# Two-layer trunk: gated linear recurrence, sliding-window attention and squared-ReLU MLPs

A Trainium2 kernel in Tile, and a series of changes to it. Each change is traced through the code, then its result is given.

The kernel keeps activations transposed, as 8 tiles of 128 channels by 1032 tokens, and runs most projections on TensorE as three F32R passes over high and low parts, in chunks of `CH` = 344 columns. ScalarE makes the high parts and evaluates the activation functions, VectorE makes the low parts and most sums, and GpSimd and the DMA queues move spills and accumulate most of the MLP output in DRAM. Each MLP forms 2x2 block products with 7 multiplications per pair, listed in `PROG`, whose weight operands `PairWeights` builds a few steps ahead in a pool of 12 `W` slots. Small tiles of tag `S` come from a pool that `swap_small` replaces between phases, and PSUM from pools that `swap_banks` replaces. Tile dependencies order readers and writers, and `tc.issue_after` adds issue-order edges on single engines.

## The inputs

The reference program's inputs, by name, type and shape:

~~~text
x_prompt: float32 [1, 1024, 1024]
x_sample: float32 [8, 1, 1024]
state_rglru_h: float32 [1, 8, 1024]
state_rglru_conv: float32 [1, 8, 3, 1024]
cache_swa_k: float32 [1, 8, 128, 4, 64]
cache_swa_v: float32 [1, 8, 128, 4, 64]
norm_mix_g: float32 [2, 1024]
norm_mlp_g: float32 [2, 1024]
lru_w_in: float32 [1, 1024, 2048]
lru_conv_w: float32 [1, 4, 1024]
lru_conv_b: float32 [1, 1024]
lru_w_a: float32 [1, 4, 256, 256]
lru_b_a: float32 [1, 1024]
lru_w_x: float32 [1, 4, 256, 256]
lru_b_x: float32 [1, 1024]
lru_lambda: float32 [1, 1024]
lru_w_out: float32 [1, 1024, 1024]
attn_w_qkv: float32 [1, 1024, 1536]
attn_q_norm: float32 [1, 64]
attn_k_norm: float32 [1, 64]
attn_sinks: float32 [1, 16]
attn_w_out: float32 [1, 1024, 1024]
mlp_w_up: float32 [2, 1024, 4096]
mlp_w_down: float32 [2, 4096, 1024]
~~~

## The kernel

This version passes the check below. Parts that the changes do not touch are left out, as marked.

~~~python
import math
from contextlib import ExitStack
import numpy as np
import concourse.bass as bass
import concourse.tile as tile
from concourse import mybir
from concourse._compat import with_exitstack
F32 = mybir.dt.float32
F32R = mybir.dt.float32r
AF = mybir.ActivationFunctionType
ALU = mybir.AluOpType
PSUM = bass.MemoryType.PSUM
P = 128
D = 1024
M8 = D // P
SEQ = 1024
NS = 8
T = SEQ + NS
CH = T // 3
NCH = 3
DFF = 4096
NB = SEQ // P
HALF = T // 2
NCK = 5
NSP = [14, 15]
CHUNKS = [[range(3 * c, min(3 * c + 3, 14)) for c in range(NCK)],
          [[14, 0, 1]] + [range(3 * c - 1, 3 * c + 2) for c in range(1, NCK)]]
KEPT = [None, 14]
RQ = 2 * P * 3
QT = T // 4
NPAIR = DFF // (2 * P)
EPS = 1e-6
MASKED = 256.0 * 1e30
SLOPES = [2.0 ** (-8.0 * (h + 1) / 16.0) for h in range(16)]
HEAD_PERM = [((2 * (t // 4) + u) * 4 + t % 4) for t in range(8) for u in range(2)]
VEC = {}
_off = 0
for _n, _w in (
    ("g_mix0", 8), ("g_mlp0", 8), ("g_mix1", 8), ("g_mlp1", 8),
    ("cw0", 8), ("cw1", 8), ("cw2", 8), ("cw3", 8), ("cb", 8),
# ... lines 41 to 45 left out
NVEC = _off
C_DIST, C_ID, C_BLK = 0, 256, 384
NCONST = 512
LRU = [(s[0], int(s[1])) for s in (
    "c1 c0 x4 g0 c2 c3 r0 c4 x5 s0 g1 c5 r1 x7 x6 s1 g2 r2 s2 c7 o5 c6 o0 o1 o3 g3 r3 s3 o6 o2 o4 o7").split()]
@with_exitstack
def trunk(ctx: ExitStack, tc: tile.TileContext, I, O):
    nc = tc.nc
    pe, act, dve, pool, sp = nc.tensor, nc.scalar, nc.vector, nc.gpsimd, nc.sync
    cp = ctx.enter_context(tc.tile_pool(name="cp", bufs=1))
    ap = ctx.enter_context(tc.tile_pool(name="ap", bufs=33))
    wp = ctx.enter_context(tc.tile_pool(name="wp", bufs=12))
    rp = ctx.enter_context(tc.tile_pool(name="rp", bufs=2))
    small = {}
    open_small = ctx.enter_context(ExitStack())
    psum = {}
    open_banks = ctx.enter_context(ExitStack())
    rs = {}
    def swap_banks(name):
        open_banks.close()
        psum["pool"] = open_banks.enter_context(tc.tile_pool(name=name, bufs=8, space=PSUM, reuse_waits="tile"))
    swap_banks("p0")
    def swap_small(name, bufs):
        open_small.close()
        small["kind"] = name[0]
        small["pool"] = open_small.enter_context(tc.tile_pool(name=name, bufs=bufs, reuse_waits="tile"))
    swap_small("s0", 9)
    cnt = [0]
    def nm(s):
        cnt[0] += 1
        return f"{s}{cnt[0]}"
    def A(s="a"):
        return ap.tile([P, T], F32, tag="A", name=nm(s))
    def W(s="w"):
        return wp.tile([P, T], F32, tag="W", name=nm(s))
    def S(s="s"):
        return small["pool"].tile([P, CH], F32, tag="S", name=nm(s))
    BANKS = {"N": 1, "P": 3, "S": 2, "T": 1, "O": 1}
    ring = ["P", "P", "P", "S", "S", "T", "O"]
    turn = [0]
    def B(tag=None):
        if tag is None:
            tag = ring[turn[0] % len(ring)]
            turn[0] += 1
        return psum["pool"].tile([P, 512], F32, tag=tag, bufs=BANKS[tag], name=nm("b" + tag))
    def DB(tag):
        return psum["pool"].tile([P, 1024], F32, tag="D" + tag, bufs=2 if tag == "G" else 1, name=nm("bD"))
    def quarters(x):
        return x.rearrange("p (b c) -> p b c", b=2)
    def inner(d):
        return quarters(d)[:, :, 0:QT]
    def r_(x):
        return x.bitcast(F32R)
    def cs(c):
        return slice(c * CH, (c + 1) * CH)
    con = cp.tile([P, NCONST], F32, name="con")
    ones = cp.tile([P, P], F32, name="ones")
    pool.memset(ones, 1.0 / D)
    vec = cp.tile([P, NVEC], F32, name="vec")
    aux = cp.tile([P, CH], F32, name="aux")
# ... lines 106 to 109 left out
    def V(n, m=0):
        o, _ = VEC[n]
        return vec[:, o + m:o + m + 1]
    def VV(n):
        o, w = VEC[n]
        return vec[:, o:o + w]
    eps = V("eps")
    raws = []
    def fetch(n):
        while len(raws) < min(n, len(units)):
            name, j, src, _ = units[len(raws)]
            direct = name[:2] != "dn" or j < 2
            if not direct and small["kind"] != "q":
                break
            if not direct:
                raws.append(small["pool"].tile([P, RQ], F32, tag="Q", name=nm("raw")))
            elif name[:2] == "ds" and j >= 2:
                raws.append(A("raw"))
            else:
                raws.append(rp.tile([P, D], F32, tag="R", name=nm("raw")))
            with ExitStack() as s:
                if name[:2] == "ds":
                    s.enter_context(tc.issue_after(last[("ds" if j else "dn") + name[2:]]))
                if name in ("k", "q") and j == 0:
                    s.enter_context(tc.issue_after(last["ds0"]))
                ins = sp.dma_start(raws[-1][:, 0:src.shape[1]], src).ins
                if j == 34 or name[:2] == "ds":
                    last[name] = ins
    def split_unit(raw, alloc, eng, parts=1):
        hi, lo = alloc("wh"), alloc("wl")
        for q in range(parts):
            sl = slice(q * D // parts, (q + 1) * D // parts)
            act.copy(r_(hi[:, sl]), raw[:, sl])
            eng.tensor_tensor(r_(lo[:, sl]), raw[:, sl], hi[:, sl], ALU.subtract)
        return hi, lo
    units = []
    loaded = {}
    def add_units(name, src, n, alloc=lambda j: W):
        for j in range(n):
            units.append((name, j, src[j], alloc(j)))
# ... lines 150 to 169 left out
    def ensure(k):
        while nloaded[0] <= min(k, len(units) - 1):
            n, j, _, alloc = units[nloaded[0]]
            fetch(nloaded[0] + (4 if n[:2] == "dn" else 2))
            if alloc is None:
                loaded[(n, j)] = raws[nloaded[0]]
            else:
                loaded[(n, j)] = split_unit(raws[nloaded[0]], alloc, dve, 2 if nloaded[0] < 4 else 1)
            nloaded[0] += 1
    def unit(n, j, ahead=2):
        k = index[(n, j)]
        for _ in range(ahead):
            if k + 1 < len(units) and units[k + 1][3] is not None:
                k += 1
        ensure(k)
        return loaded.pop((n, j))
    def passes(w, x):
        (wh, wl), (xh, xl) = w, x
        return ((wh, xh), (wh, xl), (wl, xh))
    def mm_steps(outs, w, xs, chunks, col=lambda k: k * P, ks=None):
        nk = len(xs)
        for k in ks or range(nk):
            for a, (wt, xt) in enumerate(passes(w if isinstance(w, tuple) else w[k], xs[k])):
                for o, c in zip(outs, chunks):
                    last["mm"] = pe.matmul(o, lhsT=r_(wt[:, col(k):col(k) + P]), rhs=r_(xt[:, cs(c)]),
                                           start=(k == 0 and a == 0), stop=(k == nk - 1 and a == 2)).ins
            yield
    def run(steps):
        for _ in steps:
            pass
    def mm_group(*args, **kw):
        run(mm_steps(*args, **kw))
    def banks3(tag=None):
        return [B(tag)[:, :CH] for _ in range(NCH)]
    def proj(w, xs, **kw):
        for c in range(NCH):
            o = B()[:, :CH]
            mm_group([o], w, xs, [c], **kw)
            yield c, o
    last = {}
    def proj_many(ws, xs, evac):
        for c in range(NCH):
            for i, w in enumerate(ws):
                o = B()[:, :CH]
                mm_group([o], w, xs, [c])
                evac(i, c, o)
    def split_act_dve(hi, lo, src, sl, eng=dve):
        act.copy(r_(hi[:, sl]), src)
        eng.tensor_tensor(r_(lo[:, sl]), src, hi[:, sl], ALU.subtract)
    def block_sums(ps, s, w):
        hi, lo = S("shi"), S("slo")
        act.copy(r_(hi), s)
        dve.tensor_tensor(r_(lo), s, hi, ALU.subtract)
        pe.matmul(ps, lhsT=r_(w), rhs=r_(hi), start=True, stop=False)
        pe.matmul(ps, lhsT=r_(w), rhs=r_(lo), start=False, stop=True)
    class SumSq:
        def __init__(self, eng=dve):
            self.eng = eng
            self.parts = []
        def add(self, x, m):
            s = S("sq")
            act.activation(s, x, AF.Square)
            if m in (0, M8 - 1) or (m == M8 // 2 and self.eng is not dve):
                self.parts.append(s)
            else:
                eng = self.eng if m < M8 // 2 else dve
                eng.tensor_tensor(self.parts[-1], self.parts[-1], s, ALU.add)
        def total(self, ps):
            s = self.parts[0]
            for x in self.parts[1:]:
                dve.tensor_tensor(s, s, x, ALU.add)
            block_sums(ps, s, ones)
    def rstd_m2(ps, out=None):
        r0, q = S("r0"), S("q")
        act.activation(q, ps, AF.Ln, bias=eps)
        act.activation(r0, q, AF.Exp, scale=-0.5)
        last["rstd"] = act.activation(q, r0, AF.Square).ins
        dve.scalar_tensor_tensor(q, ps, eps, q, ALU.add, ALU.mult)
        out = r0 if out is None else out
        dve.scalar_tensor_tensor(out, q, -3.0, r0, ALU.add, ALU.mult)
        return out
    def token_factors(ssq, out=None):
        ps = B("N")[:, :CH]
        with tc.high_priority():
            ssq.total(ps)
            return rstd_m2(ps, out)
    def norm_chunk(ssq, xs, gname, hs, c, engs=(dve, dve)):
        r = token_factors(ssq)
        for m in range(M8):
            t = S("t")
            dve.scalar_tensor_tensor(t, xs[m][:, cs(c)], V(gname, m), r, ALU.mult, ALU.mult)
            split_act_dve(hs[m][0], hs[m][1], t, cs(c), engs[m % 2])
    def pin_tables():
        tc.keep_in_program_order(act.preload_act_table_set("natural_log_exp_and_others"))
    def down_steps(w, srcs, xs, gname, hs, before=None, after=None, col=lambda m, k: k * P, early=0):
        for c in range(NCH):
            ssq = SumSq() if gname else None
            held = []
# ... lines 268 to 310 left out
    def factors(stat, ps):
        ssq, out = stat
        ssq.total(ps[:, :CH])
        rstd_m2(ps[:, :CH], out)
    def out_proj(name, srcs, xsrc, gname, r, spill, **kw):
        xs, ws = [], []
        def need(n):
            while len(ws) < n:
                m = len(ws)
                ws.append(unit(name, m, 0))
                xs.append(A("x"))
                sp.dma_start(xs[m], xsrc[m])
        rs["tok"] = xs
        return xs, need, entry_steps(lambda m: ws[m], srcs, xs, gname, r, spill, **kw)
    H0, H1 = slice(0, HALF), slice(HALF, T)
    def op_of(src, alloc, n):
        t = alloc("op")
        act.copy(r_(t[:, 0:n]), src)
        dve.tensor_tensor(r_(t[:, n:2 * n]), src, t[:, 0:n], ALU.subtract)
        return t[:, 0:n], t[:, n:2 * n]
    def op_at(hi, lo):
        act.copy(r_(hi), lo)
        dve.tensor_tensor(r_(lo), lo, hi, ALU.subtract)
        return hi, lo
    class TokenOps:
        def __init__(self, xs):
            self.pairs = [(xs[2 * j], xs[2 * j + 1]) for j in range(4)]
            self.ops = {n: [] for n in ("B11", "B21", "T3", "T2", "T1", "T4", "B22")}
        def make(self, name, js=range(4)):
            for j in js:
                self.ops[name].append(getattr(self, name)(*self.pairs[j], j))
        def early(self, m):
            j = m // 2
            if m < 4:
                self.make("B11", [m])
            if m >= 6:
                self.make("B21", (2 * m - 12, 2 * m - 11))
            e, o = self.pairs[j]
            if m % 2 == 0:
                dve.tensor_tensor(e[:, H0], e[:, H1], e[:, H0], ALU.subtract)
            else:
                dve.tensor_tensor(e[:, H1], o[:, H1], e[:, H1], ALU.subtract)
        def B11(self, e, o, j):
            return op_of(e[:, H0], A, HALF)
        def B21(self, e, o, j):
            return op_of(o[:, H0], A, HALF)
        def B22(self, e, o, j):
            return op_of(o[:, H1], A, HALF)
        def T3(self, e, o, j):
            return op_of(e[:, H1], A, HALF)
        def T2(self, e, o, j):
            dve.tensor_tensor(e[:, H1], o[:, H1], e[:, H0], ALU.subtract)
            return op_of(e[:, H1], A, HALF)
        def T1(self, e, o, j):
            return op_of(e[:, H0], A if j else W, HALF)
        def T4(self, e, o, j):
            dve.tensor_tensor(o[:, H0], o[:, H0], e[:, H1], ALU.subtract)
            return op_of(o[:, H0], A, HALF)
    BY = {1: ("A11", "B11"), 2: ("A12", "B21"), 3: ("S4", "B22"), 4: ("A22", "T4"),
          5: ("S1", "T1"), 6: ("S2", "T2"), 7: ("S3", "T3")}
    LOOK = 4
    ORDER = (1, 2, 6, 7, 5, 4, 3)
    SOON = (8, 9, 10, 11, 12, 13, 15)
    PROG = [("up", q, i) for q in (0, 1) for i in (1, 2)] + [("up", q, i) for i in (3, 7, 6, 5, 4) for q in (0, 1)]
    PROG += [("up", q, i) for q in range(2, NPAIR) for i in ORDER]
    NUP = len(PROG)
    PROG += [("dn", b, i) for b in range(4 * NCK) for i in ORDER]
    SUMS = {"S1": ("A21", "A22", ALU.add), "S2": ("S1", "A11", ALU.subtract),
            "S3": ("A11", "A21", ALU.subtract), "S4": ("A12", "S2", ALU.subtract)}
    class PairWeights:
        def __init__(self, layer):
            self.layer = layer
            self.builds = []
            for key in dict.fromkeys((kind, q) for kind, q, _ in PROG):
                names = ["A11", "A12", "+S1", "+S2", "+S3", "S2", "+S4", "A22", "S3", "S1", "S4"]
                if key in (("up", 0), ("up", 1)):
                    names = ["A11", "A12", "+S1", "+S2", "+S3", "+S4", "A22", "S4", "S3", "S2", "S1"]
                self.builds += [(key, n) for n in names]
            self.src = {}
            self.ops = {}
            self.n = 0
        def source(self, key, name):
            kind, q = key
            if key not in self.src:
                n = f"{kind}{self.layer}"
                ensure(index[n, 2 * q + 1])
                x, y = loaded.pop((n, 2 * q)), loaded.pop((n, 2 * q + 1))
                w = P * (4 if kind == "up" else len(CHUNKS[self.layer][q // 4]))
                self.src[key] = {"A21": x[:, 0:w], "A11": x[:, w:2 * w], "A12": y[:, 0:w], "A22": y[:, w:2 * w], "w": w}
            src = self.src[key]
            if name not in src:
                w = src["w"]
                x, y, op = SUMS[name]
                x, y = self.source(key, x), self.source(key, y)
                if name in ("S1", "S3"):
                    src[name, 1] = W("ws")
                src[name] = src[("S1" if name in ("S1", "S2") else "S3"), 1][:, slice(w, 2 * w) if name in ("S2", "S4") else slice(0, w)]
                dve.tensor_tensor(src[name], x, y, op)
            return src[name]
        def build(self, upto):
            while self.n < min(upto, len(self.builds)):
                key, name = self.builds[self.n]
                if name[0] == "+":
                    self.source(key, name[1:])
                else:
                    x = self.source(key, name)
                    self.ops[key, name] = op_of(x, W, self.src[key]["w"])
                self.n += 1
        def take(self, n):
            kind, q, i = PROG[n]
            k = (kind, q), BY[i][0]
            self.build(self.builds.index(k) + 1)
            return self.ops.pop(k)
        def look(self, n):
            kind, q, i = PROG[n]
            if n < 2 * len(ORDER):
                upto = self.builds.index(((kind, q), BY[i][0])) + 1 + LOOK
            else:
                upto = self.builds.index(((kind, q), "A11")) + SOON[ORDER.index(i)]
            self.build(upto)
    def product(d, first, w, xs):
        n = len(xs)
        for j, (xh, xl) in enumerate(xs):
            for a, (wt, xt) in enumerate(((w[0], xh), (w[0], xl), (w[1], xh))):
                for b in range(2):
                    pe.matmul(d[:, 512 * b:512 * b + QT], lhsT=r_(wt[:, j * P:j * P + P]),
                              rhs=r_(xt[:, QT * b:QT * b + QT]),
                              start=first and j == 0 and a == 0, stop=j == n - 1 and a == 2,
                              skip_group_check=not first)
    def ahead_of_up(tok, pw, m):
        if 1 <= m <= 3:
            pw.build((0, 2, 7, 11)[m])
        tok.early(m)
    def load(src, n):
        t = A("tl")
        pool.dma_start(t[:, n:2 * n], src)
        return t[:, 0:n], t[:, n:2 * n]
    PLACE = {n: slice(k * HALF, (k + 1) * HALF) for k, n in enumerate(("B11", "T3", "B21", "B22", "T1", "T2", "T4"))}
    class Ahead:
        def __init__(self, layer):
            self.sums = hsum[layer]
            self.chunks = CHUNKS[layer]
            self.left = {c: [(BY[i][1], p) for i in ORDER for p in ks if p != KEPT[layer]] for c, ks in enumerate(self.chunks)}
            self.count = {c: len(x) for c, x in self.left.items()}
            self.ops = {c: {n: [] for n in PLACE} for c in range(NCK)}
            self.raw = []
        def fetch(self, c, upto, step):
            done = self.count[c] - len(self.left[c])
            for _ in range(max(0, min(upto - done, len(self.left[c])))):
                name, p = self.left[c].pop(0)
                self.raw.append((step, c, name, load(self.sums[p][:, PLACE[name]], HALF)))
        def split(self, step):
            with tc.issue_after(last["copy"]):
                while self.raw and self.raw[0][0] <= step - 4:
                    _, c, name, t = self.raw.pop(0)
                    self.ops[c][name].append(op_at(*t))
    def sums_of(e, o, to):
        t = small["pool"].tile([P, T], F32, tag="U", name=nm("ts"))
        def put(k, x):
            act.dma_start(to[:, k * HALF:k * HALF + x.shape[1]], x)
# ... lines 471 to 481 left out
    def sums_kept(e, o, ops):
        t = small["pool"].tile([P, T], F32, tag="U", name=nm("ts"))
        def put(name, src):
            ops[name].append(op_of(src, A, HALF))
# ... lines 486 to 501 left out
    def mlp_products(layer, tok, pw, r, spill, acc, gnext, after):
        ahead = Ahead(layer)
        nsp, rest = NSP[layer], 2 * (NPAIR - NSP[layer])
        hs, raw = [], []
        xs = xd
        xs[:] = [None] * M8
        st, stores = {}, []
        def last_tile(k):
            lo, hi = A("hdl"), A("hdh")
            pool.dma_start(lo, hid[layer][k])
            return hi, lo
        for n, (kind, q, i) in enumerate(PROG):
            up = kind == "up"
            w, x = BY[i]
            if up and n in (1, 3, 5, 7, 9):
                tok.make(("B22", "T3", "T2", "T1", "T4")[n // 2])
            if n == 6:
                factors(rs.pop("late"), DB("Y"))
                swap_small(f"u{layer}", 3)
            if (kind, q, i) == ("up", nsp, 5 if nsp < NPAIR - 1 else 7):
                swap_small(f"q{layer}", 4)
                if nsp == NPAIR - 1:
                    fetch(len(raws) + 2)
            wt = pw.take(n)
            first = up and q < 2
            if i == 1:
                st[q] = {2: DB("X" if first and q == 1 else "Y"), "g": DB("G"), "e": A("he"), "o": A("ho")}
            z = st[q]
            alone = i in (1, 2, 7) or (i == 3 and first)
            if alone and i in (3, 7):
                z[i] = DB("Y" if first and q == 0 else "X")
            d = z["g"] if i in (1, 5, 6) else z[7] if i == 4 else z.get(i, z["g"])
            product(d, alone, wt, (tok if up else ahead).ops[x] if up else ahead.ops[q // 4][x])
            e, o, g = z["e"], z["o"], inner(z["g"])
            e0, e1, o0, o1 = [quarters(t[:, h]) for t in (e, o) for h in (H0, H1)]
            if i in (1, 6, 5) or i == 3:
                t, f = {1: (e0, g), 6: (o0, g), 5: (o1, g), 3: (e1, inner(d))}[i]
                with tc.high_priority():
                    last["copy"] = act.copy(t, f).ins
            if i == 2:
                dve.tensor_tensor(e0, inner(d), e0, ALU.add)
            elif i == 5:
                dve.tensor_tensor(o1, inner(z[7]), o1, ALU.add)
                if 3 in z:
                    dve.tensor_tensor(e1, g, e1, ALU.add)
            elif i == 4:
                dve.tensor_tensor(o0, inner(d), o0, ALU.add)
            ready = {4: "o", 3: "" if alone else "e", 5: "e" if 3 in z else ""}.get(i, "")
            if ready and up:
                t = z[ready]
                dve.scalar_tensor_tensor(t, t, 0.0, r, ALU.min, ALU.mult)
                act.activation(t, t, AF.Square)
                if q >= nsp:
                    act.dma_start(hid[layer][2 * (q - nsp) + (ready == "o")], t)
            elif ready:
                m, t = 2 * (q % 4) + (ready == "o"), z[ready]
                if q < 4 * NCK - 4:
                    pool.dma_start(acc[m], t, accum_op=ALU.add)
                else:
                    pool.dma_start(t, acc[m], accum_op=ALU.add)
                    xs[m] = t
            if i == (4 if 3 in z else 3):
                if up and q == KEPT[layer]:
                    stores.append(sums_kept(e, o, ahead.ops[0]))
                elif up and q < nsp:
                    stores.append(sums_of(e, o, hsum[layer][q]))
                del st[q]
            pw.look(n)
            for g in stores:
                next(g, None)
            if up and q == NPAIR - 1:
                k = ORDER.index(i)
                ahead.fetch(0, (3 if KEPT[layer] is None else 2) * (k + 1), n)
                ahead.split(n)
            elif not up:
                c, k = q // 4, 7 * (q % 4) + ORDER.index(i)
                ahead.split(n)
                if c + 1 < NCK:
# ... lines 580 to 592 left out
    def attention(hs):
        qg = cp.tile([P, 1], F32, name="qg")
        kg = cp.tile([P, 1], F32, name="kg")
        nsink = cp.tile([P, 16], F32, name="nsink")
        nsink_row = cp.tile([P, 1], F32, name="nsink_row")
# ... lines 598 to 605 left out
        den = [cp.tile([P, 4], F32, name=f"den{i}") for i in range(4)]
        def take_out(o):
            s, x = S("sq"), S("x")
            act.activation(s, o, AF.Square)
            act.copy(x, o)
            return s, x
        def qk_norm(sx, gcol):
            s, x = sx
            st = B("N")[:, :CH]
            pe.matmul(st, lhsT=blk, rhs=s, start=True, stop=True)
            r = rstd_m2(st)
            dve.scalar_tensor_tensor(x, x, gcol, r, ALU.mult, ALU.mult)
            return x
        kst = {}
        qs = {}
        lower, upper = slice(0, P // 2), slice(P // 2, P)
        def parts(x):
            hi = S("hi")
            act.copy(r_(hi), x)
            dve.tensor_tensor(r_(x), x, hi, ALU.subtract)
            return hi, x
# ... lines 627 to 671 left out
        def vblk(b, p):
            h = b // 4
            o = (b % 4) * 256 + p * P
            return [x[:, o:o + P] for x in v_tiles[h]]
        def v_proj():
            w = [unit("v", 0, 1), unit("v", 1, 1)]
            def mms(o, sl):
                n = 0
                for k in range(M8):
                    wh, wl = w[k // 4]
                    xh, xl = hs[k]
                    ws = slice((k % 4) * 256, (k % 4) * 256 + 256)
                    for xt, wt in ((xh, wh), (xh, wl), (xl, wh)):
                        pe.matmul(o, lhsT=r_(xt[:, sl]), rhs=r_(wt[:, ws]), start=(n == 0), stop=(n == 3 * M8 - 1))
                        n += 1
# ... lines 687 to 709 left out
        STEPS = [(t, b) for t in range(6) for b in range(NB)]
        STEPS += [(t, b) for t, lo, up in ((6, 0, 4), (7, 0, 4), (6, 4, 8), (7, 4, 8)) for b in range(lo, up)]
        J7 = STEPS.index((7, 3)) + 2
        osm = aux[:, 2 * P:2 * P + 8 * NS].rearrange("p (t n) -> p t n", t=8)
        live = {}
        def heads(t):
            p, i = divmod(t, 4)
            return [(2 * p + u) * 4 + i for u in range(2)]
        def bias_of(t):
            for u, hd in enumerate(heads(t)):
                o = (t % 2) * 512 + u * 256
                pool.tensor_scalar(bias2[:, o:o + 256], distM, -SLOPES[hd], 0.0, ALU.mult, ALU.add)
        def stage_a(j):
            t, b = STEPS[j]
            p, i = divmod(t, 4)
            if b == 0:
                bias_of(t)
            se, dn, s = ses[j % 4], den[j % 4], B("S")
            hd = heads(t)
            pool.tensor_copy(se[:, :, 256], nsink[:, hd[0]:hd[1] + 1:4])
            k0 = max(b - 1, 0) * P
            n = P if b == 0 else 2 * P
            for u in range(2):
                for a, y in enumerate(kst[p][u]):
                    pe.matmul(s[:, u * 256:u * 256 + 256], lhsT=r_(qs[t][u][:, b * P:b * P + P]), rhs=r_(y[:, k0:k0 + 256]),
                              start=(a == 0), stop=(a == 1))
            for u in range(2):
                o = (t % 2) * 512 + u * 256 + 256
                dve.tensor_tensor_reduce(
                    se[:, u, 256 - n:256], s[:, u * 256:u * 256 + n], bias2[:, o - n:o],
                    scale=-1.0, scalar=nsink[:, hd[u]:hd[u] + 1], op0=ALU.add, op1=ALU.min, accum_out=dn[:, u:u + 1])
                act.activation(se[:, u, 256 - n:257], se[:, u, 256 - n:257], AF.Exp, scale=-1.0,
                               bias=dn[:, u:u + 1], accum_out=dn[:, 2 + u:3 + u])
            dve.reciprocal(dn[:, 2:4], dn[:, 2:4])
            for u in range(2):
                e = se[:, u, 256 - n:256]
                pool.tensor_scalar(e, e, dn[:, 2 + u:3 + u], 0.0, ALU.mult, ALU.add)
        def stage_b(j):
            b = STEPS[j][1]
            se, pt = ses[j % 4], B("T")
            first = 1 if b == 0 else 0
            for h in range(first, 2):
                for u in range(2):
                    pe.transpose(pt[:, h * 256 + u * P:h * 256 + u * P + P], se[:, u, h * P:h * P + P], ident)
            pw = W("pt")
            hi, lo = pw[:, 0:512], pw[:, 512:1024]
            d = slice(256 * first, 512)
            act.copy(r_(hi[:, d]), pt[:, d])
            dve.tensor_tensor(r_(lo[:, d]), pt[:, d], hi[:, d], ALU.subtract)
            live["pt", j] = (hi, lo)
        def stage_c(j):
            t, b = STEPS[j]
            p = t // 4
            if b == 0 and t < 6:
                outs[t] = A("o")
            if b % 2 == 0:
# ... lines 766 to 808 left out
        def samples():
# ... lines 810 to 823 left out
            dd = cp.tile([P, 2], F32, name="dd")
# ... lines 825 to 852 left out
        def filler():
            for t in range(1, 8):
                if t == 4:
                    yield from proj_steps(("k", 1), unit("k", 1, 1), lambda *a: k_evac(1, *a))
                yield from proj_steps(("q", t), unit("q", t, 1 if t < 7 else 0), lambda *a, t=t: q_evac(t, *a))
        def split_o(t, sl):
            if t not in ohl:
                ohl[t] = (A("oh"), A("ol"))
            split_act_dve(ohl[t][0], ohl[t][1], outs[t][:, sl], sl)
# ... lines 862 to 875 left out
        def take(n):
            for _ in range(n):
                next(fill, None)
        NJ = 8 * NB
# ... lines 880 to 885 left out
        for j in range(NJ):
# ... lines 887 to 906 left out
            if j == J0 + 5:
                srcs = [ohl[t] for t in range(8)]
                r1 = A("rt")
                rs["r1"] = r1
                xs, need, fill = out_proj("wo1", srcs, spill, "g_mlp1", r1, spill1, before=between, after=ahead(1), early=EK)
        take(32 - took)
        stage_c(NJ - 1)
        for t in range(6):
            with tc.issue_after(last["o"]):
                split_o(t, slice(CH, SEQ))
        for _ in fill:
            for s in side:
# ... lines 919 to 922 left out
    for _ in range(9):
        pe.matmul(wo[:, :P], lhsT=warm[:, :P], rhs=warm[:, :P], start=True, stop=True)
    xs = [A("x") for _ in range(M8)]
    raws += [A("raw") for _ in range(2)]
    order = {}
    def queue(eng, op, *a, **kw):
        with ExitStack() as s:
            if eng in order:
                s.enter_context(tc.issue_after(order[eng]))
            order[eng] = op(*a, **kw).ins
    def put_x(eng, ms, c):
        for m in ms:
            queue(eng, eng.dma_start, xs[m][:, cs(c)], I["xT"][m][:, cs(c)])
    def put_w(q):
        for u in range(2):
            queue(sp, sp.dma_start, raws[u][:, 256 * q:256 * q + 256], units[u][2][:, 256 * q:256 * q + 256])
    put_x(act, (1, 2, 3), 0)
    put_x(sp, (0,), 0)
    put_w(0)
    put_w(1)
    put_x(sp, (4, 5), 0)
    put_w(2)
    put_x(sp, (6, 7), 0)
    put_w(3)
    with tc.issue_after(order[sp]):
        fetch(4)
    for c in (1, 2):
        put_x(sp, range(M8), c)
    order.pop(act)
    pin_tables()
    act.copy(r_(ones), ones)
    hs = [(A("hh"), A("hl")) for _ in range(M8)]
    gw = 4 * M8
    dve.tensor_scalar(vec[:, :gw], vec[:, :gw], -0.5, None, ALU.mult)
    sp8 = cp.tile([P, M8], F32, name="sp8")
    nsp8 = cp.tile([P, M8], F32, name="nsp8")
# ... lines 959 to 976 left out
    def tokens(c, ms):
        for m in ms:
            x, (hi, lo), g = xs[m][:, cs(c)], hs[m], V("g_mix0", m)
            queue(act, act.activation, r_(hi[:, cs(c)]), x, AF.Copy, scale=g)
            queue(dve, dve.scalar_tensor_tensor, r_(lo[:, cs(c)]), x, g, hi[:, cs(c)], ALU.mult, ALU.subtract)
    def squares(c):
        ssq = SumSq()
        with tc.issue_after(order[act]), tc.issue_after(order[dve]):
            for m in range(M8):
                ssq.add(xs[m][:, cs(c)], m)
        return ssq
    def factor(ssq, c):
        with tc.issue_after(last["mm"]):
            token_factors(ssq, rx[:, cs(c)])
    queue(sp, sp.dma_start, con, I["con"])
    cst = cp.tile([P, M8, 3, NS], F32, name="cst")
    pre = aux[:, 2 * P:2 * P + M8 * NS].rearrange("p (m n) -> p m n", m=M8)
    tap = S("tap")[:, :M8 * NS].rearrange("p (m n) -> p m n", m=M8)
    queue(sp, sp.dma_start, cst, I["conv_state"])
    h0 = cp.tile([P, M8, NS], F32, name="h0")
    queue(sp, sp.dma_start, h0, I["h_state"])
    sp.dma_start(O["conv"][:, :, 3:19].rearrange("p m (k n) -> p m k n", k=2), cst[:, :, 1:3, :])
    for k in range(3):
        wk = VV(f"cw{k}").unsqueeze(2).broadcast_to([P, M8, NS])
# ... lines 1001 to 1006 left out
    IN_W = (2, 3, 5, 6, 7)
    def conv_evac(m, c, o):
        if c == 0:
            xrc[m] = (A("xr"), (W if m in IN_W else A)("xc"))
        xr, xc = xrc[m]
        with tc.high_priority():
            last["xr", m] = dve.tensor_tensor(xr[:, cs(c)], o, rx[:, cs(c)], ALU.mult).ins
        act.activation(xc[:, cs(c)], xr[:, cs(c)], AF.Identity, scale=V("cw3", m), bias=V("cb", m))
    def conv(m):
        xr, xc = xrc.pop(m)
        with tc.issue_after(last["xr", m if m < 6 else 6]):
            for d, w in ((1, "cw2"), (2, "cw1"), (3, "cw0")):
                dve.scalar_tensor_tensor(xc[:, d:SEQ], xr[:, 0:SEQ - d], V(w, m), xc[:, d:SEQ], ALU.mult, ALU.add)
            dve.tensor_tensor(xc[:, SEQ:T], xc[:, SEQ:T], pre[:, m, :], ALU.add)
        pool.dma_start(O["conv"][:, m, 19:27], xr[:, SEQ:T])
        pool.dma_start(O["conv"][:, m, 0:3], xr[:, SEQ - 3:SEQ])
        hi, lo = A("xch"), A("xcl")
        split_act_dve(hi, lo, xc, slice(0, T))
        xcs[m] = (hi, lo)
        ys[m] = xc
    def xr_stage(m):
        for c, o in proj(unit("in", 8 + m, 3), hs):
            conv_evac(m, c, o)
    def xr_first():
        ws = [tuple(W("w") for _ in range(2)) for _ in range(2)]
        nloaded[0] = 2
        pair = [B()[:, :CH] for _ in range(2)]
        for q in range(4):
            tokens(0, (2 * q,))
            sl = slice(256 * q, 256 * q + 256)
            for u, (hi, lo) in enumerate(ws):
                queue(act, act.copy, r_(hi[:, sl]), raws[u][:, sl])
                queue(dve, dve.tensor_tensor, r_(lo[:, sl]), raws[u][:, sl], hi[:, sl], ALU.subtract)
            tokens(0, (2 * q + 1,))
            for k in (2 * q, 2 * q + 1):
                for o, w in zip(pair, ws):
                    mm_group([o], w, hs, [0], ks=(k,))
        with tc.issue_after(order[act]), tc.issue_after(order[dve]):
            ws += [unit("in", 8 + m, 3 - m) for m in (2, 3)]
        tokens(1, range(M8))
        pending = [(0, 0, pair[0]), (1, 0, pair[1])]
        ready = [-1]
        def flush():
            for x in [x for x in pending if x[1] <= ready[0]]:
                pending.remove(x)
                conv_evac(*x)
        def group(m, c, ssq=None):
            o = B()[:, :CH]
            for k, _ in enumerate(mm_steps([o], ws[m], hs, [c])):
                if k == 3 and ssq:
                    ready[0] += 1
                    factor(ssq, ready[0])
                    flush()
            pending.append((m, c, o))
            flush()
        with tc.issue_after(last["mm"]):
            group(2, 0)
        group(3, 0)
        s0 = squares(0)
        group(0, 1)
        group(1, 1, s0)
        tokens(2, range(M8))
        s1 = squares(1)
        group(2, 1)
        group(3, 1)
        s2 = squares(2)
        group(0, 2, s1)
        group(1, 2)
        group(2, 2, s2)
        group(3, 2)
    rr = {}
    def gates(kb):
        w = unit("gate", kb, 3)
        xk = [xcs.pop(2 * kb), xcs.pop(2 * kb + 1)]
        for mm in range(2):
            for g, b in ((1, "bx"), (0, "ba")):
                ri = A("ri")
                for c, o in proj(w, xk, col=lambda k: k * 512 + g * 256 + mm * P):
                    with tc.high_priority():
                        last["gate"] = act.activation(ri[:, cs(c)], o, AF.Sigmoid, bias=V(b, 2 * kb + mm)).ins
                if g:
                    dve.tensor_tensor(ri, ri, ys[2 * kb + mm], ALU.mult)
                rr[2 * kb + mm, g] = ri
# ... lines 1090 to 1104 left out
    def scans(kb):
        for m in (2 * kb, 2 * kb + 1):
            r, i, t = rr.pop((m, 0)), rr.pop((m, 1)), ys[m]
            with tc.issue_after(last["xr", 6 if kb else 5]):
                dve.tensor_tensor(i, t, i, ALU.mult)
            dve.tensor_tensor_scan(t[:, :SEQ], r[:, :SEQ], i[:, :SEQ], 0.0, ALU.mult, ALU.add)
            pool.tensor_tensor(t[:, SEQ:T], r[:, SEQ:T], h0[:, m, :], ALU.mult)
            pool.tensor_tensor(t[:, SEQ:T], t[:, SEQ:T], i[:, SEQ:T], ALU.add)
            pool.dma_start(O["h"][:, m, :], t[:, SEQ - 1:T])
    gos = {}
    def gate_out(m):
        y = ys.pop(m)
        for c, o in proj(unit("in", m, 3 if ("o", m) != LRU[-1] else 0), hs):
            g = S("g")
            dve.tensor_tensor(g, o, rx[:, cs(c)], ALU.mult)
            act.activation(g, g, AF.Gelu_apprx_tanh)
            dve.tensor_tensor(y[:, cs(c)], y[:, cs(c)], g, ALU.mult)
        hi, lo = A("goh"), A("gol")
        split_act_dve(hi, lo, y, slice(0, T))
        gos[m] = (hi, lo)
# ... lines 1125 to 1132 left out
    hsum = [tc.dram_tile([NSP[i], P, 7 * HALF], F32, name=f"hsum{i}") for i in range(2)]
    def ahead(layer):
        pw = rs[layer] = PairWeights(layer)
        def f(m):
            if m == 0:
                rs["tok"] = TokenOps(rs["tok"])
            ahead_of_up(rs["tok"], pw, m)
        return f
    def mlp(layer, r, spill, gnext, after):
        swap_banks(f"pu{layer}")
        return mlp_products(layer, rs.pop("tok"), rs.pop(layer), r, None, spill, gnext, after)
# ... lines 1144 to 1146 left out
    def keep(m, c):
        act.dma_start(spill[m][:, cs(c)], xd[m][:, cs(c)])
    hs = mlp(0, r0, spill0, "g_mix1", keep)
    attention(hs)
    def store(m, c):
        sp.dma_start(O["y"][m][:, cs(c)], xd[m][:, cs(c)])
    mlp(1, rs["r1"], spill1, None, store)
_OUT_SHAPES = {
# ... lines 1155 to 1162 left out
def _constants():
    con = np.zeros((P, NCONST), np.float32)
    qi = np.arange(P)[:, None]
    si = np.arange(2 * P)[None, :]
    dist = qi + P - si
    con[:, C_DIST:C_DIST + 256] = np.where((dist >= 0) & (dist < P), dist, MASKED)
    con[:, C_ID:C_ID + P] = np.eye(P)
    h = np.arange(P) // 64
    con[:, C_BLK:C_BLK + P] = (h[:, None] == h[None, :]) / 64.0
    dist_s = np.ascontiguousarray(np.broadcast_to((127 - np.arange(P)).astype(np.float32), (P, P)))
    return con, dist_s
def _mtiles(w):
    k, n = w.shape
    return w.reshape(k // P, P, n // P, P).transpose(2, 1, 0, 3).reshape(n // P, P, k)
def _pair_blocks(w):
    k, n = w.shape
    t = w.reshape(k // 256, 2, P, n // 256, 2, P).transpose(3, 4, 1, 2, 0, 5).reshape(n // 256, 2, 2, P, 2 * k // 4)
    xy = np.stack([np.stack([t[:, 1, 0], t[:, 0, 0]], 2), np.stack([t[:, 0, 1], t[:, 1, 1]], 2)], 1)
    return xy.reshape(n // P, P, k)
def _down_units(w, chunks):
    out = []
    pairs = w.reshape(NPAIR, 2 * P, -1)
    for ks in chunks:
        b = _pair_blocks(np.concatenate([pairs[k] for k in ks]))
        out.append(np.concatenate([b, np.zeros((len(b), P, D - b.shape[2]), b.dtype)], 2))
    rest = w[2 * P * sum(len(c) for c in chunks):]
    return np.concatenate(out + [rest.reshape(len(rest) // P, P, D)])
def _layout(a):
    f = lambda n: np.asarray(a[n])
    out = {}
    x = np.concatenate([f("x_prompt")[0], f("x_sample")[:, 0]], 0)
    out["xT"] = x.T.reshape(M8, P, T)
    out["w_in"] = _mtiles(f("lru_w_in")[0])
    out["w_gate"] = np.stack([f("lru_w_a")[0], f("lru_w_x")[0]], 1).reshape(4, 2, 2, P, 256).transpose(0, 3, 2, 1, 4).reshape(4, P, D)
    out["w_out0"] = _mtiles(f("lru_w_out")[0])
    out["w_up"] = np.stack([_pair_blocks(f("mlp_w_up")[l]) for l in range(2)])
    for l in range(2):
        out[f"w_dn{l}"] = _down_units(f("mlp_w_down")[l], CHUNKS[l])
    perm = np.concatenate([np.arange(h * 64, h * 64 + 64) for h in HEAD_PERM])
    wqkv = f("attn_w_qkv")[0]
    wv = wqkv[:, 1280:1536].reshape(2, 4, P, 256).transpose(0, 2, 1, 3).reshape(2, P, D)
    out["w_qkv"] = np.concatenate([_mtiles(wqkv[:, perm]), _mtiles(wqkv[:, 1024:1280]), wv])
    out["w_out1"] = _mtiles(f("attn_w_out")[0][perm])
    vec = np.zeros((P, NVEC), np.float32)
    def put(n, v):
        o, w = VEC[n]
        vec[:, o:o + w] = v
    cols = lambda v: v.reshape(M8, P).T
    put("g_mix0", cols(f("norm_mix_g")[0]))
    put("g_mix1", cols(f("norm_mix_g")[1]))
# ... lines 1213 to 1220 left out
    put("qg", np.tile(f("attn_q_norm")[0], 2)[:, None])
    put("kg", np.tile(f("attn_k_norm")[0], 2)[:, None])
# ... lines 1223 to 1236 left out
def _build(arrays):
    import concourse.bacc as bacc
    nc = bacc.Bacc("TRN2", target_bir_lowering=False, num_devices=1)
    I = {n: nc.dram_tensor(n, a.shape, mybir.dt.from_np(a.dtype), kind="ExternalInput").ap() for n, a in arrays.items()}
    O = {n: nc.dram_tensor("o_" + n, s, F32, kind="ExternalOutput").ap() for n, s in _OUT_SHAPES.items()}
    with tile.TileContext(nc) as tc:
        trunk(tc, I, O)
    return nc
# ... lines 1245 to 1265 left out
~~~

## The check

Each version is built for the chip and then run in the instruction-level simulator with its race detector on. The run must end, and the outputs must be finite and agree with the reference within bounds. A version can fail by a data race (a PSUM bank conflict among them), a semaphore race, a deadlock, NaN or inf, wrong values, a read of memory that it has not written, or a refusal by the build. The simulator fills memory that was never written with NaN and refuses most reads of bytes that still belong to an earlier tile. Tile gives a tile its slot at its first write; tiles of one tag take their slots in the order in which the code first writes them, while other ready work may be reordered; a deadlock over slots is found when the kernel is built.

## Change 1, to the kernel above

~~~diff
--- before.py
+++ after.py
@@ -225,15 +225,17 @@
     class SumSq:
         def __init__(self, eng=dve):
             self.eng = eng
+            self.last = None
             self.parts = []
         def add(self, x, m):
             s = S("sq")
-            act.activation(s, x, AF.Square)
+            sq = act.activation(s, x, AF.Square).ins
             if m in (0, M8 - 1) or (m == M8 // 2 and self.eng is not dve):
                 self.parts.append(s)
             else:
                 eng = self.eng if m < M8 // 2 else dve
-                eng.tensor_tensor(self.parts[-1], self.parts[-1], s, ALU.add)
+                self.last = eng.tensor_tensor(self.parts[-1], self.parts[-1], s, ALU.add).ins
+            return sq, self.last
         def total(self, ps):
             s = self.parts[0]
             for x in self.parts[1:]:
@@ -731,8 +733,10 @@
             n = P if b == 0 else 2 * P
             for u in range(2):
                 for a, y in enumerate(kst[p][u]):
-                    pe.matmul(s[:, u * 256:u * 256 + 256], lhsT=r_(qs[t][u][:, b * P:b * P + P]), rhs=r_(y[:, k0:k0 + 256]),
-                              start=(a == 0), stop=(a == 1))
+                    for g in range(2):
+                        g = slice(64 * g, 64 * g + 64)
+                        pe.matmul(s[:, u * 256:u * 256 + 256], lhsT=r_(qs[t][u][g, b * P:b * P + P]), rhs=r_(y[g, k0:k0 + 256]),
+                                  start=(a == 0 and g.start == 0), stop=(a == 1 and g.start == 64))
             for u in range(2):
                 o = (t % 2) * 512 + u * 256 + 256
                 dve.tensor_tensor_reduce(
@@ -934,8 +938,7 @@
         for m in ms:
             queue(eng, eng.dma_start, xs[m][:, cs(c)], I["xT"][m][:, cs(c)])
     def put_w(q):
-        for u in range(2):
-            queue(sp, sp.dma_start, raws[u][:, 256 * q:256 * q + 256], units[u][2][:, 256 * q:256 * q + 256])
+        queue(sp, sp.dma_start, raws[q // 2][:, 512 * (q % 2):512 * (q % 2) + 512], I["w_first"][q])
     put_x(act, (1, 2, 3), 0)
     put_x(sp, (0,), 0)
     put_w(0)
@@ -983,7 +986,8 @@
         ssq = SumSq()
         with tc.issue_after(order[act]), tc.issue_after(order[dve]):
             for m in range(M8):
-                ssq.add(xs[m][:, cs(c)], m)
+                sq, add = ssq.add(xs[m][:, cs(c)], m)
+                order[act], order[dve] = sq, add or order[dve]
         return ssq
     def factor(ssq, c):
         with tc.issue_after(last["mm"]):
@@ -1028,19 +1032,22 @@
         for c, o in proj(unit("in", 8 + m, 3), hs):
             conv_evac(m, c, o)
     def xr_first():
-        ws = [tuple(W("w") for _ in range(2)) for _ in range(2)]
+        wf = [tuple(W("w") for _ in range(2)) for _ in range(2)]
+        first = [wf[k // 4] for k in range(M8)]
+        at = [lambda k, u=u: k // 2 % 2 * 512 + u * 256 + k % 2 * P for u in range(2)]
+        ws = [first, first]
         nloaded[0] = 2
         pair = [B()[:, :CH] for _ in range(2)]
         for q in range(4):
             tokens(0, (2 * q,))
-            sl = slice(256 * q, 256 * q + 256)
-            for u, (hi, lo) in enumerate(ws):
-                queue(act, act.copy, r_(hi[:, sl]), raws[u][:, sl])
-                queue(dve, dve.tensor_tensor, r_(lo[:, sl]), raws[u][:, sl], hi[:, sl], ALU.subtract)
+            sl = slice(512 * (q % 2), 512 * (q % 2) + 512)
+            hi, lo = wf[q // 2]
+            queue(act, act.copy, r_(hi[:, sl]), raws[q // 2][:, sl])
+            queue(dve, dve.tensor_tensor, r_(lo[:, sl]), raws[q // 2][:, sl], hi[:, sl], ALU.subtract)
             tokens(0, (2 * q + 1,))
             for k in (2 * q, 2 * q + 1):
-                for o, w in zip(pair, ws):
-                    mm_group([o], w, hs, [0], ks=(k,))
+                for u in range(2):
+                    mm_group([pair[u]], first, hs, [0], ks=(k,), col=at[u])
         with tc.issue_after(order[act]), tc.issue_after(order[dve]):
             ws += [unit("in", 8 + m, 3 - m) for m in (2, 3)]
         tokens(1, range(M8))
@@ -1052,7 +1059,7 @@
                 conv_evac(*x)
         def group(m, c, ssq=None):
             o = B()[:, :CH]
-            for k, _ in enumerate(mm_steps([o], ws[m], hs, [c])):
+            for k, _ in enumerate(mm_steps([o], ws[m], hs, [c], **({"col": at[m]} if m < 2 else {}))):
                 if k == 3 and ssq:
                     ready[0] += 1
                     factor(ssq, ready[0])
@@ -1193,6 +1200,7 @@
     x = np.concatenate([f("x_prompt")[0], f("x_sample")[:, 0]], 0)
     out["xT"] = x.T.reshape(M8, P, T)
     out["w_in"] = _mtiles(f("lru_w_in")[0])
+    out["w_first"] = out["w_in"][M8:M8 + 2].reshape(2, P, 4, 256).transpose(2, 1, 0, 3).reshape(4, P, 512)
     out["w_gate"] = np.stack([f("lru_w_a")[0], f("lru_w_x")[0]], 1).reshape(4, 2, 2, P, 256).transpose(0, 3, 2, 1, 4).reshape(4, P, D)
     out["w_out0"] = _mtiles(f("lru_w_out")[0])
     out["w_up"] = np.stack([_pair_blocks(f("mlp_w_up")[l]) for l in range(2)])
~~~

The change loads the first two input weight units as four contiguous blocks of `w_first`, makes `squares` advance `order`, and splits each score matmul in `stage_a` into two 64-partition matmuls. Two things are to be checked: whether the two row halves in `stage_a` never write the same bank of `s` at the same time, and whether `at` picks the columns that `w_first` holds for each `k`.

`s` is `B("S")`, a `[P, 512]` F32 tile: 2 KiB per partition, one bank. For each `u` and `a`, the loop over `g` issues two matmuls into the same 256 columns `s[:, u * 256:u * 256 + 256]`, both on all 128 output partitions. Their operands `qs[t][u][g, b * P:b * P + P]` start at SBUF partitions 0 and 64 with 64 rows each, so they use two row tiles of the array.

The Trainium skill's TensorE page says that matmuls on different row groups run concurrently; its PSUM page forbids row tiles to write one bank and quadrant together and leaves the ordering to software. The two halves are neighbouring PE instructions, nothing makes the second wait for the first to finish, and `start` and `stop` set accumulation flags, not order. Two 256-column streams write all four quadrants of one bank at once.

`w_first[k // 2]` holds tile `k` at `u * 256 + k % 2 * P`, and `put_w` places that block at column `512 * (q % 2)` of `raws[q // 2]`. `at` is right, so the pair in `s` is the one fault.

Verdict: it fails with a data race.

Result: the version failed with a data race.

~~~text
PsumBankConflict: PSUM bank conflict (core 0): PE WRITE(bS1383_12009) and the earlier PE WRITE(bS1383_12009) both use PSUM bank 3, partitions 0-31, and nothing orders them: the earlier instruction is PE instruction #7810 and engine PE is only synchronized with PE instructions through #7664. PSUM collision: two Tensor Engine matmuls from different row tiles (stationary operands at SBUF partitions 0 and 64, tiling mode 64x128) write the same PSUM bank quadrant (partitions 0-127 and 0-127) without ordering. The PE array runs different row tiles of one tiling mode concurrently; on trn2 this is NRT error 1004 (PSUM_COLLISION) at 4 or more fp32 columns per matmul and silently wrong sums at 1-2 columns. Order the two with a semaphore wait, or put them on different banks. (neuron-cc's scheduler fences such pairs, in a pass concourse does not run; Tile serializes the accesses to each PSUM bank.)
[cut]
~~~

## Change 2, to the kernel above

~~~diff
--- before.py
+++ after.py
@@ -225,15 +225,17 @@
     class SumSq:
         def __init__(self, eng=dve):
             self.eng = eng
+            self.last = None
             self.parts = []
         def add(self, x, m):
             s = S("sq")
-            act.activation(s, x, AF.Square)
+            sq = act.activation(s, x, AF.Square).ins
             if m in (0, M8 - 1) or (m == M8 // 2 and self.eng is not dve):
                 self.parts.append(s)
             else:
                 eng = self.eng if m < M8 // 2 else dve
-                eng.tensor_tensor(self.parts[-1], self.parts[-1], s, ALU.add)
+                self.last = eng.tensor_tensor(self.parts[-1], self.parts[-1], s, ALU.add).ins
+            return sq, self.last
         def total(self, ps):
             s = self.parts[0]
             for x in self.parts[1:]:
@@ -934,8 +936,7 @@
         for m in ms:
             queue(eng, eng.dma_start, xs[m][:, cs(c)], I["xT"][m][:, cs(c)])
     def put_w(q):
-        for u in range(2):
-            queue(sp, sp.dma_start, raws[u][:, 256 * q:256 * q + 256], units[u][2][:, 256 * q:256 * q + 256])
+        queue(sp, sp.dma_start, raws[q // 2][:, 512 * (q % 2):512 * (q % 2) + 512], I["w_first"][q])
     put_x(act, (1, 2, 3), 0)
     put_x(sp, (0,), 0)
     put_w(0)
@@ -983,7 +984,8 @@
         ssq = SumSq()
         with tc.issue_after(order[act]), tc.issue_after(order[dve]):
             for m in range(M8):
-                ssq.add(xs[m][:, cs(c)], m)
+                sq, add = ssq.add(xs[m][:, cs(c)], m)
+                order[act], order[dve] = sq, add or order[dve]
         return ssq
     def factor(ssq, c):
         with tc.issue_after(last["mm"]):
@@ -1028,19 +1030,22 @@
         for c, o in proj(unit("in", 8 + m, 3), hs):
             conv_evac(m, c, o)
     def xr_first():
-        ws = [tuple(W("w") for _ in range(2)) for _ in range(2)]
+        wf = [tuple(W("w") for _ in range(2)) for _ in range(2)]
+        first = [wf[k // 4] for k in range(M8)]
+        at = [lambda k, u=u: k // 2 % 2 * 512 + u * 256 + k % 2 * P for u in range(2)]
+        ws = [first, first]
         nloaded[0] = 2
         pair = [B()[:, :CH] for _ in range(2)]
         for q in range(4):
             tokens(0, (2 * q,))
-            sl = slice(256 * q, 256 * q + 256)
-            for u, (hi, lo) in enumerate(ws):
-                queue(act, act.copy, r_(hi[:, sl]), raws[u][:, sl])
-                queue(dve, dve.tensor_tensor, r_(lo[:, sl]), raws[u][:, sl], hi[:, sl], ALU.subtract)
+            sl = slice(512 * (q % 2), 512 * (q % 2) + 512)
+            hi, lo = wf[q // 2]
+            queue(act, act.copy, r_(hi[:, sl]), raws[q // 2][:, sl])
+            queue(dve, dve.tensor_tensor, r_(lo[:, sl]), raws[q // 2][:, sl], hi[:, sl], ALU.subtract)
             tokens(0, (2 * q + 1,))
             for k in (2 * q, 2 * q + 1):
-                for o, w in zip(pair, ws):
-                    mm_group([o], w, hs, [0], ks=(k,))
+                for u in range(2):
+                    mm_group([pair[u]], first, hs, [0], ks=(k,), col=at[u])
         with tc.issue_after(order[act]), tc.issue_after(order[dve]):
             ws += [unit("in", 8 + m, 3 - m) for m in (2, 3)]
         tokens(1, range(M8))
@@ -1052,7 +1057,7 @@
                 conv_evac(*x)
         def group(m, c, ssq=None):
             o = B()[:, :CH]
-            for k, _ in enumerate(mm_steps([o], ws[m], hs, [c])):
+            for k, _ in enumerate(mm_steps([o], ws[m], hs, [c], **({"col": at[m]} if m < 2 else {}))):
                 if k == 3 and ssq:
                     ready[0] += 1
                     factor(ssq, ready[0])
@@ -1193,6 +1198,7 @@
     x = np.concatenate([f("x_prompt")[0], f("x_sample")[:, 0]], 0)
     out["xT"] = x.T.reshape(M8, P, T)
     out["w_in"] = _mtiles(f("lru_w_in")[0])
+    out["w_first"] = out["w_in"][M8:M8 + 2].reshape(2, P, 4, 256).transpose(2, 1, 0, 3).reshape(4, P, 512)
     out["w_gate"] = np.stack([f("lru_w_a")[0], f("lru_w_x")[0]], 1).reshape(4, 2, 2, P, 256).transpose(0, 3, 2, 1, 4).reshape(4, P, D)
     out["w_out0"] = _mtiles(f("lru_w_out")[0])
     out["w_up"] = np.stack([_pair_blocks(f("mlp_w_up")[l]) for l in range(2)])
~~~

The change loads the first two input weight units as four contiguous blocks of `w_first`, and has `squares` record its last instructions in `order`. Two things are to be checked: whether `first` and `at` select, for each `k` and `u`, the block that `put_w` loaded, and whether instructions queued behind `squares` through `order` leave no cycle with the slots of tag `S`.

The reshape to `(2, P, 4, 256)` and the transpose put tile `k` of unit `u` into `w_first[k // 2]` at column `u * 256 + k % 2 * 128`. `put_w(q)` loads that block into `raws[q // 2]` from column `512 * (q % 2)`, and the split keeps the place through `wf[q // 2]` and `sl`. For `k` = 5, `u` = 1 that is `wf[1]`, column 0 + 256 + 128 = 384; `first[5]` is `wf[1]` and `at[1](5)` is 384. The selection matches.

`swap_small("s0", 9)` gives 9 `S` slots. In `squares`, the tiles of `m` 0 and 7 stay in `parts`; the other six are released by the add of their own iteration. `s0` is consumed inside `group(1, 1, s0)`, ahead of `squares(1)`, so `s1` and `s2` hold 4 together, and `tap` makes 5. The remaining 4 are what `shi`, `slo`, `r0` and `q` take.

Through `order`, `tokens(2, range(M8))` waits behind `squares(0)`, and it takes no `S` tile. For `s1` and `s2` the matmuls that `factor` queues behind read those tokens; for `s0` they read those of `tokens(1, range(M8))`, which come before `squares(0)`. So every edge points backwards and no circle closes.

Verdict: it passes the check.

Result: the version passed the check.

## Change 3, on top of change 2

~~~diff
--- before.py
+++ after.py
@@ -372,11 +372,13 @@
           5: ("S1", "T1"), 6: ("S2", "T2"), 7: ("S3", "T3")}
     LOOK = 4
     ORDER = (1, 2, 6, 7, 5, 4, 3)
+    FINAL = (1, 2, 6, 7, 5, 3, 4)
+    LASTS = (("up", NPAIR - 1), ("dn", 4 * NCK - 1))
     SOON = (8, 9, 10, 11, 12, 13, 15)
     PROG = [("up", q, i) for q in (0, 1) for i in (1, 2)] + [("up", q, i) for i in (3, 7, 6, 5, 4) for q in (0, 1)]
-    PROG += [("up", q, i) for q in range(2, NPAIR) for i in ORDER]
+    PROG += [("up", q, i) for q in range(2, NPAIR) for i in (FINAL if ("up", q) in LASTS else ORDER)]
     NUP = len(PROG)
-    PROG += [("dn", b, i) for b in range(4 * NCK) for i in ORDER]
+    PROG += [("dn", b, i) for b in range(4 * NCK) for i in (FINAL if ("dn", b) in LASTS else ORDER)]
     SUMS = {"S1": ("A21", "A22", ALU.add), "S2": ("S1", "A11", ALU.subtract),
             "S3": ("A11", "A21", ALU.subtract), "S4": ("A12", "S2", ALU.subtract)}
     class PairWeights:
@@ -435,10 +437,11 @@
         for j, (xh, xl) in enumerate(xs):
             for a, (wt, xt) in enumerate(((w[0], xh), (w[0], xl), (w[1], xh))):
                 for b in range(2):
-                    pe.matmul(d[:, 512 * b:512 * b + QT], lhsT=r_(wt[:, j * P:j * P + P]),
-                              rhs=r_(xt[:, QT * b:QT * b + QT]),
-                              start=first and j == 0 and a == 0, stop=j == n - 1 and a == 2,
-                              skip_group_check=not first)
+                    ins = pe.matmul(d[:, 512 * b:512 * b + QT], lhsT=r_(wt[:, j * P:j * P + P]),
+                                    rhs=r_(xt[:, QT * b:QT * b + QT]),
+                                    start=first and j == 0 and a == 0, stop=j == n - 1 and a == 2,
+                                    skip_group_check=not first).ins
+        return ins
     def ahead_of_up(tok, pw, m):
         if 1 <= m <= 3:
             pw.build((0, 2, 7, 11)[m])
@@ -526,14 +529,18 @@
                     fetch(len(raws) + 2)
             wt = pw.take(n)
             first = up and q < 2
+            final = (kind, q) in LASTS
             if i == 1:
                 st[q] = {2: DB("X" if first and q == 1 else "Y"), "g": DB("G"), "e": A("he"), "o": A("ho")}
             z = st[q]
-            alone = i in (1, 2, 7) or (i == 3 and first)
+            alone = i in (1, 2, 7) or (i == 3 and (first or final))
             if alone and i in (3, 7):
-                z[i] = DB("Y" if first and q == 0 else "X")
+                z[i] = DB("Y" if first and q == 0 or final and i == 3 else "X")
             d = z["g"] if i in (1, 5, 6) else z[7] if i == 4 else z.get(i, z["g"])
-            product(d, alone, wt, (tok if up else ahead).ops[x] if up else ahead.ops[q // 4][x])
+            with ExitStack() as s:
+                if final and i != 1:
+                    s.enter_context(tc.issue_after(last["product"]))
+                last["product"] = product(d, alone, wt, (tok if up else ahead).ops[x] if up else ahead.ops[q // 4][x])
             e, o, g = z["e"], z["o"], inner(z["g"])
             e0, e1, o0, o1 = [quarters(t[:, h]) for t in (e, o) for h in (H0, H1)]
             if i in (1, 6, 5) or i == 3:
@@ -544,11 +551,11 @@
                 dve.tensor_tensor(e0, inner(d), e0, ALU.add)
             elif i == 5:
                 dve.tensor_tensor(o1, inner(z[7]), o1, ALU.add)
-                if 3 in z:
-                    dve.tensor_tensor(e1, g, e1, ALU.add)
+            if i == (3 if final else 5) and 3 in z:
+                dve.tensor_tensor(e1, g, e1, ALU.add)
             elif i == 4:
                 dve.tensor_tensor(o0, inner(d), o0, ALU.add)
-            ready = {4: "o", 3: "" if alone else "e", 5: "e" if 3 in z else ""}.get(i, "")
+            ready = {4: "o", 3: "" if alone and not final else "e", 5: "e" if 3 in z else ""}.get(i, "")
             if ready and up:
                 t = z[ready]
                 dve.scalar_tensor_tensor(t, t, 0.0, r, ALU.min, ALU.mult)
~~~

The change runs product 3 before product 4 in the last pair of each phase, gives product 3 its own `DB("Y")` tile, and chains that pair's products with `issue_after`. Two things are to be checked: whether `e1` holds both the product and `g` before `e` is used, and whether `PairWeights.look`, still indexed by `ORDER`, builds weights without a cycle over `W` slots.

In a last pair `3 in z` is false at product 5, which copies `g` to `o1` and leaves `e1` alone. Product 3 is `alone`: it starts a new sum in `z[3]`, `act.copy` moves that to `e1`, and `if i == (3 if final else 5) and 3 in z:` then adds `g`, the sum of products 1, 6 and 5. Product 4 writes `z[7]`, so `g` is unchanged. `ready` is `"e"` at that step, and the uses of `e` are traced after the add on the same tile. The single `DB("Y")` slot is free once the add for product 2 has read `z[2]`.

Each later pair has 11 builds, with `A22` at index 7 and `S4` at 10. After products 7 and 5, `look` reaches 11 and 12, so `S4` exists before product 3. After product 3 it reaches 15, and after product 4 the 13 builds nothing.

With only product 4 outstanding, the held `W` tiles are at most `A22`, the next pair's `A11` and `A12`, and one sum tile: 4 of 12. Product 4 needs no new `W` slot, so no build waits in a circle. `ahead.fetch`, indexed by `ORDER` too, asks for the rest of chunk 0 after product 3 of the last `up` pair and for nothing more after product 4, which takes no `A` tile.

Verdict: it passes the check.

Result: the version passed the check.
